# A change to a kernel

A Trainium2 kernel in Tile. Each change is traced through the code before it is run; then its result is given, and at the end why.

## The inputs

From the reference program:

~~~python
D_MODEL = 2048
BATCH = 1
SEQ = 256
DEPTH = 1
ML_HEADS = 8
ML_QK_DIM = D_MODEL // 2 // ML_HEADS
ML_V_DIM = D_MODEL // ML_HEADS
ML_QK_WIDTH = ML_HEADS * ML_QK_DIM
ML_WIDTH = ML_HEADS * ML_V_DIM
GATE_SOFTCAP = 15.0
DN_HEADS = 16
DN_HEAD_DIM = D_MODEL // DN_HEADS
DN_WIDTH = DN_HEADS * DN_HEAD_DIM
CONV_WIDTH = 4
CHUNK = 64
NORM_EPS = 1e-6
IN_SIZES = (ML_QK_WIDTH, ML_QK_WIDTH, ML_WIDTH, ML_WIDTH, ML_WIDTH, ML_HEADS, ML_HEADS,
            3 * DN_WIDTH, DN_WIDTH, DN_HEADS, DN_HEADS,
            D_MODEL, D_MODEL)
IN_DIM = sum(IN_SIZES)
OUT_DIM = ML_WIDTH + DN_WIDTH
MIX_WIDTH = D_MODEL
ATTN_HEAD_DIM = 64
ATTN_WIDTH = MIX_WIDTH // 2
ATTN_HEADS = ATTN_WIDTH // ATTN_HEAD_DIM
DILATION_PATTERNS = ((128, 1), (512, 4), (2048, 16))
QBLK = 128
GLA_WIDTH = MIX_WIDTH - ATTN_WIDTH
GLA_HEADS = 4
GLA_KEY_WIDTH = GLA_WIDTH // 2
GLA_HEAD_DK = GLA_KEY_WIDTH // GLA_HEADS
GLA_HEAD_DV = GLA_WIDTH // GLA_HEADS
GLA_GATE_RANK = 16
GLA_GATE_TAU = 16.0
def setup_inputs(seed=0):
    out = dict(first_inputs(seed))
    for name, value in second_inputs(seed + 1).items():
        if name != "x":
            out[name + "_2"] = value
    return out
def setup_inputs(seed=0):
    import zlib
    import numpy as np
    out = dict(_drawn_inputs(seed))
    spreads = {}
    factors = {'ml_i_bias': 46.945,
     'ml_norm_w': 6.756,
     'dn_norm_w': 3.417,
     'attn_norm_w_2': 3.099,
     'gla_gate_b_fwd_2': 4.585,
     'gla_gate_b_bwd_2': 4.789,
     'gla_norm_w_2': 6.306,
     'ffn_norm_w_2': 4.014,
     'final_norm_w_2': 7.942,
     'rel_bias_table_2': 2.883}
    for name, (base, spread) in spreads.items():
        noise = np.random.default_rng([zlib.crc32(name.encode()), seed]).standard_normal(out[name].shape)
        drawn = base * np.exp(spread * noise) if base else spread * noise
        out[name] = __import__('jax').numpy.asarray(drawn.astype(out[name].dtype))
    for name, factor in factors.items():
        out[name] = (out[name] * factor).astype(out[name].dtype)
    return out
~~~

## The kernel

This version passes the check below. Parts that the changes do not touch are left out, as marked.

~~~python
import math
from collections import deque
from contextlib import ExitStack
import numpy as np
import concourse.bass as bass
import concourse.tile as tile
from concourse import mybir
from concourse._compat import with_exitstack
F32 = mybir.dt.float32
F32R = mybir.dt.float32r
AF = mybir.ActivationFunctionType
ALU = mybir.AluOpType
AX = mybir.AxisListType
PSUM = bass.MemoryType.PSUM
DRAM = bass.MemoryType.DRAM
P = 128
D = 2048
S = 256
EPS = 1e-6
NEG = -1e30
MH, DH, AH, GH = 8, 16, 16, 4
HID = 5632
HALF = HID // 2
C_ID, C_TRIU, C_TRIL, C_MNEG, C_SEG, C_ONE = 0, 128, 256, 384, 512, 768
C_N = 770
V_NW, V_MLN, V_DNN, V_AN, V_GN, V_FN, V_GBF, V_GBB = 0, 16, 32, 33, 49, 57, 73, 77
V_N = 81
def _bucket(rel):
    nb = 16
    ret = np.where(rel > 0, nb, 0)
    n = np.abs(rel)
    me = nb // 2
    large = me + (np.log(np.maximum(n, 1) / me) / math.log(1024 / me) * (nb - me)).astype(np.int64)
    large = np.minimum(large, nb - 1)
    return ret + np.where(n < me, n, large)
# ... lines 36 to 51 left out
class Chunk:
    def __init__(self, src, width, nk, opnd, done, k0=0, narrow=False):
        self.src, self.width, self.nk, self.opnd, self.done, self.k0 = src, width, nk, opnd, done, k0
        self.narrow = narrow
        self.per = max(1, min(nk, 2048 // width))
        self.po = None
class Opnd:
    def __init__(self, n):
        self.t = [None] * n
        self.cols = [0] * n
    def ready(self, k):
        return self.cols[k] == 1
    def part(self, i, k, t):
        a, j = self.t[k][i], self.t[k][2]
        return a[:, j, :] if t is None else a[:, j, t * P:(t + 1) * P]
    def hi(self, k, t=None):
        return self.part(0, k, t)
    def lo(self, k, t=None):
        return self.part(1, k, t)
@with_exitstack
def kernel_body(ctx, tc, a, out, dbg=None):
    nc = tc.nc
    PE, V, A, G, SP = nc.tensor, nc.vector, nc.scalar, nc.gpsimd, nc.sync
    cst = ctx.enter_context(tc.tile_pool(name="cst", bufs=1))
    wp = ctx.enter_context(tc.tile_pool(name="wp", bufs=2))
    ap_ = ctx.enter_context(tc.tile_pool(name="act", bufs=1))
    pg = ctx.enter_context(tc.tile_pool(name="pg", bufs=21))
    hp_ = ctx.enter_context(tc.tile_pool(name="hp", bufs=4))
    mp = ctx.enter_context(tc.tile_pool(name="mp", bufs=4))
    vp = ctx.enter_context(tc.tile_pool(name="vp", bufs=2))
    sm = ctx.enter_context(tc.tile_pool(name="sm", bufs=2))
    pm = ctx.enter_context(tc.tile_pool(name="pm", bufs=4, space=PSUM))
    ps = ctx.enter_context(tc.tile_pool(name="ps", bufs=4, space=PSUM))
    dr = ctx.enter_context(tc.tile_pool(name="dr", bufs=1, space=DRAM))
    uid = [0]
    def nm(s):
        uid[0] += 1
        return f"{s}{uid[0]}"
    def page(dt=F32):
        return pg.tile([P, 1024], dt, tag="pg", name=nm("pg"))
    def half():
        return hp_.tile([P, 512], F32, tag="hp", name=nm("hp"))
    def m15():
        return mp.tile([P, 384], F32, tag="mp", name=nm("mp"))
    def bank():
        return ps.tile([P, 512], F32, tag="sp", name=nm("sp"))
    def small(n, tag, bufs=2, rows=P):
        return sm.tile([rows, n], F32, tag=tag, name=nm(tag), bufs=bufs)
    def v3(t, b):
        return t.rearrange("p (a b) -> p a b", b=b)
    def bc(x, n):
        return x.unsqueeze(2).to_broadcast([x.shape[0], x.shape[1], n])
    def mid(x, n):
        return x.unsqueeze(1).to_broadcast([x.shape[0], n, x.shape[1]])
    def mul(o, x, y):
        V.tensor_tensor(out=o, in0=x, in1=y, op=ALU.mult)
    def ts(o, x, s, op=ALU.mult):
        V.tensor_scalar(out=o, in0=x, scalar1=s, scalar2=None, op0=op)
    def ts2(o, x, s1, s2, op0, op1):
        V.tensor_scalar(out=o, in0=x, scalar1=s1, scalar2=s2, op0=op0, op1=op1)
    def stt(o, x, s, y, op0, op1):
        V.scalar_tensor_tensor(out=o, in0=x, scalar=s, in1=y, op0=op0, op1=op1)
    def act(o, x, f, **kw):
        A.activation(out=o, in_=x, func=f, **kw)
    def mm(o, l, r, start=True, stop=True):
        PE.matmul(o, l, r, start=start, stop=stop)
    con = cst.tile([P, C_N], F32, name="con")
    A.dma_start(out=con[:, :P], in_=a["consts"][:, :P])
# ... lines 120 to 124 left out
    one = con[:, C_ONE:C_ONE + 1]
    mhalf = cst.tile([P, 64], F32, name="mhalf")
    V.memset(mhalf, -0.5)
    def tr(o, x):
        n = x.shape[0]
        PE.transpose(o, x, ident[:n, :n])
    def rsq(o, x, n):
        G.tensor_tensor(out=o, in0=x, in1=mhalf[:x.shape[0], :n], op=ALU.pow)
    xv = a["x"].rearrange("b (t p) d -> p (b t) d", p=P)
    vr = cst.tile([P, 2, P], F32, name="vr")
    vm = cst.tile([V_N, P], F32, name="vm")
    cw = a["dn_conv_w"].rearrange("o j (b p) -> (o j b) p", p=P)
    def vec_load(nme, row, n):
        A.dma_start(out=vm[row:row + n, :], in_=a[nme].rearrange("o (k p) -> (o k) p", p=P))
    vec_load("norm_w", V_NW, 16)
    xin = [page() for _ in range(4)]
    def x_load(c):
        SP.dma_start(out=v3(xin[c], 512), in_=xv[:, :, c * 512:(c + 1) * 512])
    hb_ = cst.tile([P, 48], F32, name="hb_")
    def late_loads():
        for nme, row, n in (("ml_norm_w", V_MLN, 16), ("dn_norm_w", V_DNN, 1), ("attn_norm_w_2", V_AN, 16),
                            ("gla_norm_w_2", V_GN, 8), ("ffn_norm_w_2", V_FN, 16), ("gla_gate_b_fwd_2", V_GBF, 4),
                            ("gla_gate_b_bwd_2", V_GBB, 4)):
            vec_load(nme, row, n)
        A.dma_start(out=vr[:, 0, :], in_=cw[0:128])
        A.dma_start(out=vr[:64, 1, :], in_=cw[128:192])
        A.dma_start(out=con[:, P:], in_=a["consts"][:, P:])
        for nme, c0, n in (("ml_i_bias", 0, 8), ("ml_f_bias", 8, 8), ("dn_a_log", 16, 16), ("dn_dt_bias", 32, 16)):
            A.dma_start(out=hb_[:, c0:c0 + n], in_=a[nme].to_broadcast([P, n]))
    chunks = []
    pieces = []
    def add(ch):
        ci = len(chunks)
        chunks.append(ch)
        m = -(-ch.nk // ch.per)
        k = 0
        for i in range(m):
            n = (ch.nk - k + m - i - 1) // (m - i)
            pieces.append((ch, k, n))
            k += n
        return ci
    raw, split = {}, {}
    def load(i):
        if i >= len(pieces) or i in raw:
            return
        ch, k, n = pieces[i]
        w = wp.tile([P, 2048], F32, tag="wr", name=nm("wr"), bufs=3)
        wv = v3(w[:, :n * ch.width], ch.width)
        c = 0
        for src in ch.src:
            cw_ = src.shape[1]
            SP.dma_start(out=wv[:, :, c:c + cw_],
                         in_=src[(ch.k0 + k) * P:(ch.k0 + k + n) * P, :].rearrange("(k p) n -> p k n", p=P))
            c += cw_
        raw[i] = w
    def cut(i):
        if i >= len(pieces) or i in split:
            return
        ch, k, n = pieces[i]
        w = raw.pop(i)
        sz = n * ch.width
        h = wp.tile([P, 2048], F32R, tag="wh", name=nm("wh"))
        l = wp.tile([P, 2048], F32R, tag="wl", name=nm("wl"))
        A.copy(out=h[:, :sz], in_=w[:, :sz])
        V.tensor_tensor(out=l[:, :sz], in0=w[:, :sz], in1=h[:, :sz].bitcast(F32), op=ALU.subtract)
        split[i] = (v3(h[:, :sz], ch.width), v3(l[:, :sz], ch.width))
    sides = deque()
    def advance():
        for _ in range(len(sides)):
            g = sides.popleft()
            try:
                next(g)
                sides.append(g)
            except StopIteration:
                pass
    def run_stream():
        load(1)
        for i in range(len(pieces)):
            ch, k0, n = pieces[i]
            load(i + 2)
            cut(i)
            cut(i + 1)
            wh, wl = split.pop(i)
            if ch.po is None:
                ch.po = [pm.tile([P, 512], F32, tag="mm", name=nm("mm")) for _ in range(1 if ch.narrow else 2)]
            for j in range(n):
                k = k0 + j
                kk = ch.k0 + k
                while not ch.opnd.ready(kk):
                    assert sides, "operand never ready"
                    advance()
# ... lines 216 to 230 left out
            if k0 + n == ch.nk:
                g = ch.done(ch.po)
                if g is not None:
                    try:
                        next(g)
                        sides.append(g)
                    except StopIteration:
                        pass
        while sides:
            advance()
    def operand(nat, op, k0, kn, scale, hi, lo, j0=0):
        for j in range(0, kn, 2):
            b = bank()
            b3 = v3(b, S)
            w = min(2, kn - j)
            for q in range(w):
                for t in range(2):
                    tr(b3[:, q, t * P:(t + 1) * P], nat[:, t, (j + q) * P:(j + q + 1) * P])
            yield
            for q in range(w):
                h = hi[:, j0 + j + q, :]
                l = lo[:, j0 + j + q, :]
                sc = scale(j + q)
                if sc is None:
                    A.copy(out=h, in_=b3[:, q, :])
                    V.tensor_tensor(out=l, in0=b3[:, q, :], in1=h.bitcast(F32), op=ALU.subtract)
                else:
                    act(h, b3[:, q, :], AF.Copy, scale=sc)
                    stt(l, b3[:, q, :], sc, h.bitcast(F32), ALU.mult, ALU.subtract)
                op.t[k0 + j + q] = (hi, lo, j0 + j + q)
                op.cols[k0 + j + q] = 1
            yield
    vt = cst.tile([P, 192 + V_N], F32, name="vt")
    nwt = cst.tile([P, 16], F32, name="nwt")
    def conv_w(j, blk):
        return vt[:, j * 48 + blk:j * 48 + blk + 1]
    def vec(row):
        return vt[:, 192 + row:193 + row]
    def new_act():
        h = ap_.tile([P, 16, S], F32R, tag="ah", name=nm("ah"))
        l = ap_.tile([P, 16, S], F32R, tag="al", name=nm("al"))
        return h, l
# ... lines 273 to 283 left out
        V.tensor_copy(out=nwt, in_=b[:, 0:16])
# ... lines 285 to 291 left out
        V.tensor_copy(out=vt, in_=b[:, :192 + V_N])
# ... lines 293 to 296 left out
        V.tensor_reduce(out=ms, in_=v3(ssx, 4), axis=AX.X, op=ALU.add)
# ... lines 298 to 302 left out
    rstd = cst.tile([P, 2], F32, name="rstd")
    rstdh = cst.tile([P, 2], F32, name="rstdh")
    rstdq = cst.tile([P, 2], F32, name="rstdq")
    def evac(o, po, sc, w=512):
        act(o[:, 0, :], po[0][:, :w], AF.Copy, scale=sc[:, 0:1])
        ts(o[:, 1, :], po[1][:, :w], sc[:, 1:2])
# ... lines 309 to 313 left out
        V.reciprocal(out=d, in_=d)
# ... lines 315 to 321 left out
    beta = cst.tile([P, 32], F32, name="beta")
    ngam = cst.tile([P, 32], F32, name="ngam")
    egam = cst.tile([P, 32], F32, name="egam")
    kdec = cst.tile([P, 32], F32, name="kdec")
    gsc = dr.tile([32, P], F32, name="gsc")
    def turn(po, w, sc, o):
        x = m15()[:w, :S]
        A.copy(out=x, in_=po[0][:w, :S])
        yield
        b = bank()
        for t in range(2):
            tr(b[:, t * w:(t + 1) * w], x[:, t * P:(t + 1) * P])
        yield
        for t in range(2):
            ts(o[:, t, :], b[:, t * w:(t + 1) * w], sc[:, t:t + 1])
    def first_gates(po):
        n = cst.tile([P, 2, 48], F32, name="fg")
        yield from turn(po, 48, rstd, n)
        sides.append(ml_if(n[:, :, 32:48]))
        yield from dn_ba(n[:, :, 0:32])
    def dn_ba(n3):
# ... lines 343 to 346 left out
        V.reciprocal(out=beta, in_=e)
        x = small(32, "bax", 1)
        V.tensor_tensor(out=v3(x, 16), in0=n3[:, :, 16:32], in1=mid(hb_[:, 32:48], 2), op=ALU.add)
        ab = small(32, "baa", 1)
        act(ab, x, AF.Abs)
        act(ab, ab, AF.Exp, scale=-1.0)
# ... lines 353 to 362 left out
        b2 = bank()
# ... lines 364 to 367 left out
        V.tensor_tensor(out=kdec, in0=b2[:, 0:32], in1=ngam, op=ALU.add)
        act(kdec, kdec, AF.Exp)
        gm = small(32, "bagm", 1)
        V.tensor_copy(out=gm, in_=b[:, 0:32])
        yield
        b = bank()
        tr(b[:32, :P], gm)
        gt = small(P, "bagt", 1, rows=32)
        V.tensor_copy(out=gt, in_=b[:32, :P])
        SP.dma_start(out=gsc, in_=gt)
        yield
    def conv_chunk(po, blk, dst, key):
        n = page()
        n3 = v3(n, 512)
        evac(n3, po, rstd)
        yield
        c = page()
        c3 = v3(c, S)
        for hp in range(2):
            b = bank()
            b3 = v3(b, S)
            for q in range(2):
                for t in range(2):
                    tr(b3[:, q, t * P:(t + 1) * P], n3[:, t, (2 * hp + q) * P:(2 * hp + q + 1) * P])
            yield
            for q in range(2):
                h = 2 * hp + q
                act(c3[:, h, :], b3[:, q, :], AF.Copy, scale=conv_w(3, blk + h))
                for s in (1, 2, 3):
                    stt(c3[:, h, s:], b3[:, q, :S - s], conv_w(3 - s, blk + h), c3[:, h, s:], ALU.mult, ALU.add)
            yield
        th = page()
        act(th, c, AF.Tanh, scale=0.5)
        stt(c, th, 1.0, c, ALU.add, ALU.mult)
        dst[key] = c3
        yield
    opb = Opnd(16)
    def silu2(o, po, sch, w=512):
        for t in range(2):
            act(o[:, t, :], po[t][:, :w], AF.Tanh, scale=sch[:, t:t + 1])
        for t in range(2):
            stt(o[:, t, :], o[:, t, :], 1.0, po[t][:, :w], ALU.add, ALU.mult)
    def dn_z(po, st):
        z = page()
        z3 = v3(z, 512)
        silu2(z3, po, rstdh)
        st["z"] = z3
        yield
    def dn_group(g, st):
        gb = page()
        gb3 = v3(gb, P)
        src = bass.AP(tensor=gsc.tensor, offset=gsc[4 * g:4 * g + 1, :].offset, ap=[[0, P], [16 * P, 2], [1, 512]])
        G.dma_start(out=v3(gb, 512), in_=src)
        V.tensor_tensor(out=gb3, in0=gb3, in1=mid(mneg, 8), op=ALU.add)
        for u in range(8):
            col = (u // 4) * 16 + 4 * g + u % 4
            act(gb3[:, u, :], gb3[:, u, :], AF.Exp, bias=ngam[:, col:col + 1])
        while "k" not in st:
            yield
        kT = st["k"]
        lt = page()
        lt3 = v3(lt, P)
        for c in range(2):
            b = bank()
            for h in range(4):
                s = slice(c * P, (c + 1) * P)
                mm(v3(b, P)[:, h, :], kT[:, h, s], kT[:, h, s])
            yield
            mul(lt[:, c * 512:(c + 1) * 512], b, gb[:, c * 512:(c + 1) * 512])
        dg = page()
        mul(v3(dg, P), lt3, mid(ident, 8))
        n2 = small(16, "n2")
        V.tensor_reduce(out=n2[:, 8:16], in_=v3(dg, P), axis=AX.X, op=ALU.add)
        ts(n2[:, 8:16], n2[:, 8:16], 4 * EPS, ALU.add)
        rr = small(16, "rr")
        rsq(rr[:, 8:16], n2[:, 8:16], 8)
        yield
        cc = small(8, "cc")
        bt = beta.rearrange("p (c h) -> p c h", c=2)[:, :, 4 * g:4 * g + 4]
        mul(cc, rr[:, 8:16], rr[:, 8:16])
        mul(v3(cc, 4), v3(cc, 4), bt)
        ysc = small(8, "ysc")
        stt(ysc, n2[:, 8:16], 0.5, rr[:, 8:16], ALU.mult, ALU.mult)
        kd = kdec[:, 4 * g:4 * g + 4]
        mul(lt3, lt3, bc(cc, P))
        yield
        li = dr.tile([8, 4, 32, 32], F32, name=f"li{g}")
        xo = dr.tile([8, 4, 32, 32], F32, name=f"xo{g}")
        yo = dr.tile([8, 4, 32, 32], F32, name=f"yo{g}")
        for q in range(4):
            r = slice(32 * q, 32 * q + 32)
            G.dma_start(out=li[:, q, :, :].rearrange("u s t -> s u t"), in_=lt3[r, :, r])
        nb = page()[:32, :]
        n3 = v3(nb, 32)
        G.dma_start(out=nb, in_=li.rearrange("u q s t -> (u q) (s t)"))
        xb = page()[:32, :]
        x3 = v3(xb, 32)
# ... lines 465 to 468 left out
        G.memset(y, 0.0)
        x = half()
        xh3 = v3(x, 64)
        G.memset(x, 0.0)
        yield
        tp = page()[:32, :]
        for j in range(31):
            m_ = 31 - j
            t3 = tp[:, :m_ * (j + 1)].rearrange("p (a b) -> p a b", b=j + 1)
            mul(t3, n3[:, j, j + 1:32].unsqueeze(2).to_broadcast([32, m_, j + 1]),
                x3[:, j, 0:j + 1].unsqueeze(1).to_broadcast([32, m_, j + 1]))
            V.tensor_tensor(out=x3[:, j + 1:32, 0:j + 1], in0=x3[:, j + 1:32, 0:j + 1], in1=t3, op=ALU.subtract)
            if j % 4 == 3:
                yield
        V.tensor_copy(out=v3(tp, 32), in_=x3.rearrange("p a b -> p b a"))
        G.dma_start(out=xo.rearrange("u q s t -> (u q) (s t)"), in_=xb)
        G.dma_start(out=yo.rearrange("u q s t -> (u q) (s t)"), in_=tp)
        for q in range(4):
            r = slice(32 * q, 32 * q + 32)
            if q < 3:
                G.dma_start(out=xh3[r, :, 32 * (q % 2):32 * (q % 2) + 32], in_=xo[:, q, :, :].rearrange("u s t -> s u t"))
            G.dma_start(out=y3[r, :, r], in_=yo[:, q, :, :].rearrange("u s t -> s u t"))
        while "q" not in st:
            yield
        qT = st["q"]
        sq = page()
        act(sq, qT.rearrange("p a b -> p (a b)"), AF.Square)
        yield
        b = bank()
        sq3 = v3(sq, S)
        for c in range(2):
            for h in range(4):
                mm(b[:, c * 4 + h:c * 4 + h + 1], sq3[:, h, c * P:(c + 1) * P], one)
        yield
        ts(n2[:, 0:8], b[:, 0:8], 4 * EPS, ALU.add)
        rsq(rr[:, 0:8], n2[:, 0:8], 8)
        ke = page()
        ke3 = v3(ke, P)
        for c in range(2):
            b = bank()
            for h in range(4):
                s = slice(c * P, (c + 1) * P)
                mm(v3(b, P)[:, h, :], kT[:, h, s], qT[:, h, s])
            yield
            mul(ke[:, c * 512:(c + 1) * 512], b, gb[:, c * 512:(c + 1) * 512])
        m = half()
        m3 = v3(m, 64)
        def tile_mm(o, l, r_, row, col):
            PE.matmul(o, l, r_, start=True, stop=True, tile_position=(row, col))
        b = bank()
        for u in range(8):
# ... lines 520 to 526 left out
        b2 = bank()
# ... lines 528 to 540 left out
        V.tensor_copy(out=m[64:128, :], in_=b[64:128, :])
# ... lines 542 to 561 left out
        kn = half()
        b3 = bank()
# ... lines 564 to 575 left out
        A.copy(out=s1, in_=b)
# ... lines 577 to 581 left out
        A.copy(out=o[:, 0:512], in_=b0)
# ... lines 583 to 589 left out
        V.tensor_tensor(out=yy[:, 512:], in0=yy[:, 512:], in1=tmp, op=ALU.subtract)
# ... lines 591 to 606 left out
        V.tensor_tensor(out=o[:, 512:], in0=o[:, 512:], in1=b, op=ALU.add)
        sq = page()
        act(sq, o, AF.Square)
        so = small(8, "so")
        V.tensor_reduce(out=so, in_=v3(sq, P), axis=AX.X, op=ALU.add)
# ... lines 612 to 627 left out
        hi, lo = page(F32R), page(F32R)
        yield from operand(v3(o, 512), opb, 4 * g, 4, lambda j: vec(V_DNN), v3(hi, S), v3(lo, S))
    opa = Opnd(16)
    mem_ = cst.tile([P, 16], F32, name="mem_")
    aco = cst.tile([P, 16], F32, name="aco")
    msc = dr.tile([8, S], F32, name="msc")
    def ml_if(src):
        n = small(32, "if", 1)
        n3 = v3(n, 16)
        yield
        V.tensor_tensor(out=n3, in0=src, in1=mid(hb_[:, 0:16], 2), op=ALU.add)
        act(n, n, AF.Tanh, scale=1.0 / 15)
# ... lines 640 to 643 left out
        act(x, x, AF.Exp, scale=-1.0)
# ... lines 645 to 648 left out
        bi = bank()
# ... lines 650 to 658 left out
        V.tensor_copy(out=lf, in_=bf[:8, :S])
        V.tensor_tensor_scan(out=ff, data0=lf, data1=lf, initial=0.0, op0=ALU.add, op1=ALU.bypass)
        V.tensor_tensor(out=aa, in0=bi[:8, :S], in1=ff, op=ALU.subtract)
        V.tensor_tensor_scan(out=gg, data0=aa, data1=aa, initial=0.0, op0=ALU.max, op1=ALU.max)
        V.tensor_tensor(out=ff, in0=ff, in1=gg, op=ALU.add)
        ts(gg, gg, -1.0)
        SP.dma_start(out=msc, in_=gg)
# ... lines 666 to 671 left out
        V.tensor_copy(out=aco, in_=b[:, 0:16])
        act(mem_, b[:, 16:32], AF.Exp, scale=-1.0)
        yield
    def to_T(po, sc, dst, key):
        n = page()
        n3 = v3(n, 512)
        evac(n3, po, sc)
        yield
        c = page()
        c3 = v3(c, S)
        for hp in range(2):
            b = bank()
            b3 = v3(b, S)
            for q in range(2):
                for t in range(2):
                    tr(b3[:, q, t * P:(t + 1) * P], n3[:, t, (2 * hp + q) * P:(2 * hp + q + 1) * P])
            yield
            if hp:
                V.tensor_copy(out=c[:, 512:], in_=b)
            else:
                A.copy(out=c[:, :512], in_=b)
        dst[key] = c3
        yield
    def ml_v(po, st):
        x = vp.tile([P, 4, 257], F32, tag="vx", name=nm("vx"))
        for t in range(2):
            o = x[:, 2 * t:2 * t + 2, 0:256]
            if t:
                ts(o, v3(po[t], 256), rstd[:, t:t + 1])
            else:
                act(o, v3(po[t], 256), AF.Copy, scale=rstd[:, t:t + 1])
        V.memset(x[:, :, 256:257], 1.0)
        st["v"] = x
        yield
    def ml_o(po, st):
        o = page()
        o3 = v3(o, 512)
        for t in range(2):
            act(o3[:, t, :], po[t], AF.Tanh, scale=rstdh[:, t:t + 1])
        st["o"] = o
        yield
    def ml_z(po, st):
        z = page()
        silu2(v3(z, 512), po, rstdh)
        o = st["o"]
        stt(z, o, 1.0, z, ALU.add, ALU.mult)
        st["g"] = z
        yield
# ... lines 720 to 723 left out
        gb = gst["gb"]
# ... lines 725 to 761 left out
        V.tensor_tensor(out=v3(den, 2), in0=v3(den, 2), in1=v3(mem_, 8)[:, :, 2 * p:2 * p + 2], op=ALU.max)
        V.reciprocal(out=den, in_=den)
# ... lines 764 to 781 left out
        hi, lo = page(F32R), page(F32R)
# ... lines 783 to 785 left out
    hw = [None] * 4
    ssh = cst.tile([P, 8], F32, name="ssh")
    ssw = cst.tile([P, 8], F32, name="ssw")
    rf = cst.tile([P, 2], F32, name="rf")
    p2 = cst.tile([P, 2], F32, name="p2")
    p2h = cst.tile([P, 2], F32, name="p2h")
    p2a = cst.tile([P, 2], F32, name="p2a")
    p2g = cst.tile([P, 2], F32, name="p2g")
    st_y = {"n": 0}
    def y_gate(po, key, st):
        t_ = page()
        for t in range(2):
            act(v3(t_, 512)[:, t, :], po[t], AF.Tanh, scale=rstdh[:, t:t + 1])
        st[key] = t_
        yield
    def y_b(po, n, st):
        xr = page()
        G.dma_start(out=v3(xr, 512), in_=xv[:, :, n * 512:(n + 1) * 512])
        fb = half()
        G.dma_start(out=fb, in_=a["final_norm_w"].unsqueeze(0)[:, n * 512:(n + 1) * 512].to_broadcast([P, 512]))
        g = v3(st["gb"], 512)
        for t in range(2):
            stt(g[:, t, :], g[:, t, :], 1.0, po[t], ALU.add, ALU.mult)
        st["x"], st["fb"] = xr, fb
        yield
    def y_a(po, n, st):
# ... lines 812 to 815 left out
        ga, gb, xr, fb = st["ga"], st["gb"], st["x"], st["fb"]
        V.tensor_tensor(out=ga, in0=ga, in1=gb, op=ALU.add)
# ... lines 818 to 824 left out
        hw[n] = h
# ... lines 826 to 850 left out
        yield from operand(v3(h, 512), op2, 4 * n, 4, lambda j: vec(V_AN + 4 * n + j), act2["t"][0], act2["t"][1], 4 * n)
    def y_gate_last(po, key, st):
        yield from y_gate(po, key, st)
        st_y["gates"] = True
    opm = Opnd(16)
    zsc = dr.tile([16, 512], F32, name="zsc")
    def bias_rows():
        oh = hp_.tile([32, 512], F32, tag="hp", name="oh")
        lc = hp_.tile([16, 512], F32, tag="hp", name="lc")
        tb = small(16, "tb", 1, rows=32)
        G.dma_start(out=oh, in_=a["tables"][0:32, :])
        G.dma_start(out=lc, in_=a["tables"][32:48, :])
        G.dma_start(out=tb, in_=a["rel_bias_table_2"])
# ... lines 864 to 867 left out
        V.tensor_tensor(out=lc, in0=b[:16, :], in1=lc, op=ALU.add)
        G.dma_start(out=zsc, in_=lc)
        yield
    def at_v(po, dst, key):
        n = page()
        evac(v3(n, 512), po, p2)
        dst[key] = v3(n, 512)
        yield
    def at_group(g, st):
        while "v" not in st or "k" not in st or "q" not in st:
            yield
        q, k, v = st["q"], st["k"], st["v"]
        o = page()
        o4 = o.rearrange("p (t h d) -> p t h d", t=2, h=8)
        for h in range(8):
            head = 8 * g + h
            bi = m15()
            z = zsc[head:head + 1, :]
            G.dma_start(out=bi, in_=bass.AP(tensor=z.tensor, offset=z.offset, ap=[[1, P], [1, 384]]))
            r = slice(64 * (h % 2), 64 * (h % 2) + 64)
            b = bank()
            for i in range(2):
                t = 1 - i
                mm(b[:, i * S:(i + 1) * S], q[r, h // 2, t * P:(t + 1) * P], k[r, h // 2, :])
            yield
            s = half()
            ov = bass.AP(tensor=bi.tensor, offset=bi.offset + 383, ap=[list(bi.ap[0]), [-P, 2], [-1, S]])
            V.tensor_tensor(out=v3(s, S), in0=v3(b, S), in1=ov, op=ALU.add)
            mx = small(2, "mx")
            V.tensor_reduce(out=mx, in_=v3(s, S), axis=AX.X, op=ALU.max, negate=True)
            if h % 2 == 0:
                sums = small(4, "sums")
            for i in range(2):
                t = 1 - i
                c = (h % 2) + 2 * t
                act(s[:, i * S:(i + 1) * S], s[:, i * S:(i + 1) * S], AF.Exp, bias=mx[:, i:i + 1],
                    accum_out=sums[:, c:c + 1])
            yield
            b = bank()
            b3 = v3(b, S)
            for i in range(2):
                t = 1 - i
                for kt in range(2):
                    tr(b3[:, kt, t * P:(t + 1) * P], s[:, i * S + kt * P:i * S + (kt + 1) * P])
            yield
            pt = half()
            A.copy(out=pt, in_=b)
            yield
            if h % 2 == 0:
                bo = bank()
                bo4 = bo[:, 0:256].rearrange("p (t h d) -> p t h d", t=2, h=2)
            for t in range(2):
                for kt in range(2):
                    mm(bo4[:, t, h % 2, :], v3(pt, S)[:, kt, t * P:(t + 1) * P], v[:, kt, h * 64:(h + 1) * 64],
                       start=(kt == 0), stop=(kt == 1))
            if h % 2 == 1:
                yield
                V.reciprocal(out=sums, in_=sums)
                for t in range(2):
                    mul(o4[:, t, h - 1:h + 1, :], bo4[:, t, :, :], bc(sums[:, 2 * t:2 * t + 2], 64))
        if dbg is not None and "at" in dbg:
            G.dma_start(out=dbg["at"].rearrange("(t p) d -> p t d", p=P)[:, :, g * 512:(g + 1) * 512], in_=v3(o, 512))
        yield
        hi, lo = page(F32R), page(F32R)
        yield from operand(v3(o, 512), opm, 4 * g, 4, lambda j: None, v3(hi, S), v3(lo, S))
    gst = {}
    def gla_lr(po):
        n = small(64, "glr", 1)
        n3 = v3(n, 32)
        yield from turn(po, 32, p2, n3)
        gw = page()[:16, :]
        for i, nme in enumerate(("gla_gate_w_fwd_2", "gla_gate_w_bwd_2")):
            G.dma_start(out=gw[:, i * 512:(i + 1) * 512], in_=a[nme].rearrange("o r c -> (o r) c"))
        yield
        lr = []
        for i in range(2):
            b = bank()
            for t in range(2):
                tr(b[:16, t * P:(t + 1) * P], n3[:, t, i * 16:(i + 1) * 16])
            l_ = m15()[:16, :S]
            V.tensor_copy(out=l_, in_=b[:16, :S])
            lr.append(l_)
        yield
        gst["G"] = []
        for i in range(2):
            x = page()
            e = page()
            for hp in range(2):
                b = bank()
                for q in range(2):
                    h = 2 * hp + q
                    mm(b[:, q * S:(q + 1) * S], gw[:, i * 512 + h * P:i * 512 + (h + 1) * P], lr[i])
                yield
                for q in range(2):
                    h = 2 * hp + q
                    act(x[:, h * S:(h + 1) * S], b[:, q * S:(q + 1) * S], AF.Identity,
                        bias=vec((V_GBB if i else V_GBF) + h))
            act(e, x, AF.Abs)
            act(e, e, AF.Exp, scale=-1.0)
            act(e, e, AF.Ln, bias=1.0)
            stt(x, x, 0.0, e, ALU.min, ALU.subtract)
            yield
            for h in range(4):
                s_ = slice(h * S, (h + 1) * S)
                if i:
                    r0, r1 = e[:, s_], x[:, s_]
                    V.tensor_tensor_scan(out=r0[:, ::-1], data0=seg, data1=r1[:, ::-1], initial=0.0,
                                         op0=ALU.mult, op1=ALU.add)
                else:
                    V.tensor_tensor_scan(out=e[:, s_], data0=seg, data1=x[:, s_], initial=0.0,
                                         op0=ALU.mult, op1=ALU.add)
            gst["G"].append(v3(e, S))
            yield
    def gla_v(po, i):
        n = page()
        evac(v3(n, 512), po, p2)
        gst[f"v{i}"] = n
        yield
# ... lines 986 to 1061 left out
    def gla_r(po, i):
        s = page()
        s3 = v3(s, 512)
        silu2(s3, po, p2h)
        while "f" not in gst:
            yield
        f = gst["f"]
        o = v3(gst["o"][i], 512)
        for t in range(2):
            for q in range(2):
                c = slice(q * 256, (q + 1) * 256)
                stt(o[:, t, c], o[:, t, c], f[:, t * 4 + 2 * i + q:t * 4 + 2 * i + q + 1], s3[:, t, c], ALU.mult, ALU.mult)
        if dbg is not None and "gl" in dbg:
            G.dma_start(out=dbg["gl"].rearrange("(t p) d -> p t d", p=P)[:, :, i * 512:(i + 1) * 512], in_=o)
        yield
        hi, lo = page(F32R), page(F32R)
        yield from operand(o, opm, 8 + 4 * i, 4, lambda j: vec(V_GN + 4 * i + j), v3(hi, S), v3(lo, S))
    op3 = Opnd(16)
    act3 = {}
    ss3 = cst.tile([P, 8], F32, name="ss3")
    r3 = cst.tile([P, 2], F32, name="r3")
    r3h = cst.tile([P, 2], F32, name="r3h")
    sc3 = cst.tile([P, 2], F32, name="sc3")
# ... lines 1085 to 1106 left out
    gate = {}
    def ff_gate(po, key, w):
        s = page()
        s3 = v3(s[:, :2 * w], w)
        silu2(s3, po, r3h, w)
        gate[key] = s3
        yield
    def ff_up(po, key, w, hf, k0):
        s3 = gate.pop(key)
        for t in range(2):
            stt(s3[:, t, :], po[t][:, :w], sc3[:, t:t + 1], s3[:, t, :], ALU.mult, ALU.mult)
        yield
        hi, lo = page(F32R), page(F32R)
        yield from operand(s3, opf[hf], k0, w // P, lambda j: None, v3(hi, S), v3(lo, S))
    ss4 = cst.tile([P, 8], F32, name="ss4")
    fin = {}
    def ff_down(po, n, hf):
# ... lines 1124 to 1127 left out
        if hf == 1:
            jk = half()
            for t in range(2):
                act(jk, h[:, t, :], AF.Square, accum_out=ss4[:, t * 4 + n:t * 4 + n + 1])
            if n % 2 == 0:
                fin["p"] = page()
            fb = fin["p"][:, (n % 2) * 512:(n % 2) * 512 + 512]
            G.dma_start(out=fb, in_=a["final_norm_w_2"].unsqueeze(0)[:, n * 512:(n + 1) * 512].to_broadcast([P, 512]))
            fin[n] = fb
            if n == 3:
                m_ = small(2, "ms2")
                V.tensor_reduce(out=m_, in_=v3(ss4, 4), axis=AX.X, op=ALU.add)
                ts2(m_, m_, 1.0 / D, EPS, ALU.mult, ALU.add)
                r4 = small(2, "r4")
                rsq(r4, m_, 2)
                ov = out.rearrange("b (t p) d -> p (b t) d", p=P)
                for q in range(4):
                    hq = v3(hw[q], 512)
                    for t in range(2):
                        stt(hq[:, t, :], hq[:, t, :], r4[:, t:t + 1], fin[q], ALU.mult, ALU.mult)
                    SP.dma_start(out=ov[:, :, q * 512:(q + 1) * 512], in_=hq)
    w1 = a["w_in"].rearrange("o k n -> (o k) n")
    wo = a["w_out"].rearrange("o k n -> (o k) n")
    w2 = a["w_in_2"].rearrange("o k n -> (o k) n")
# ... lines 1152 to 1155 left out
    def with_side(gen, *more):
        def done(po):
            for m_ in more:
                sides.append(m_)
            return gen(po)
        return done
    def c1(col, done, w=512):
        add(Chunk([w1[:, col:col + w]], w, 16, op1, done))
    for g in range(4):
        st = {}
        base = 8208 + 512 * g
        if g == 0:
            add(Chunk([w1[:, 16400:16432], w1[:, 8192:8208]], 48, 16, op1, first_gates, narrow=True))
        c1(base, lambda po, st=st, g=g: (sides.append(dn_group(g, st)), conv_chunk(po, 4 * g, st, "q"))[1])
        c1(base + 2048, lambda po, st=st, g=g: conv_chunk(po, 16 + 4 * g, st, "k"))
        c1(base + 4096, lambda po, st=st, g=g: conv_chunk(po, 32 + 4 * g, st, "v"))
        c1(base + 6144, lambda po, st=st: dn_z(po, st))
    for G4 in range(2):
        gs = {}
        def ml_q(po, gs=gs, G4=G4):
            gb = page()
            gs["gb"] = gb
            src = bass.AP(tensor=msc.tensor, offset=msc[4 * G4:4 * G4 + 1, :].offset, ap=[[0, P], [1, 1024]])
            G.dma_start(out=gb, in_=src)
            return to_T(po, rstdq, gs, "q")
# ... lines 1181 to 1187 left out
    for n in range(4):
        st = {}
# ... lines 1190 to 1193 left out
        add(Chunk([wo[0:2048, c]], 512, 16, opa, lambda po, st=st, n=n: y_a(po, n, st)))
    def c2(col, done, w=512):
        add(Chunk([w2[:, col:col + w]], w, 16, op2, done))
    c2(3072, lambda po: (sides.append(bias_rows()), to_T(po, p2g, gst, "q"))[1])
    c2(3584, lambda po: to_T(po, p2, gst, "k"))
    add(Chunk([w2[:, 6144:6176]], 32, 16, op2, gla_lr, narrow=True))
    c2(4096, lambda po: gla_v(po, 0))
    c2(4608, lambda po: (sides.append(gla_heads()), gla_v(po, 1))[1])
    for g in range(2):
        st = {}
        c2(512 * g, lambda po, st=st: to_T(po, p2a, st, "q"))
        c2(1024 + 512 * g, lambda po, st=st: to_T(po, p2, st, "k"))
        c2(2048 + 512 * g, lambda po, st=st, g=g: (sides.append(at_group(g, st)), at_v(po, st, "v"))[1])
    for i in range(2):
        c2(5120 + 512 * i, lambda po, i=i: gla_r(po, i))
    for n in range(4):
        add(Chunk([wo2[:, n * 512:(n + 1) * 512]], 512, 16, opm, lambda po, n=n: mix_out(po, n)))
    for hf in range(2):
        off = 0
# ... lines 1213 to 1223 left out
_INS = ["x", "norm_w", "w_in", "ml_i_bias", "ml_f_bias", "ml_norm_w", "dn_conv_w", "dn_a_log", "dn_dt_bias",
# ... lines 1225 to 1227 left out
def kernel(**inputs):
# ... lines 1229 to 1236 left out
    for key, arr in arrays.items():
        args[key[3:-5]] = nc.dram_tensor(key, arr.shape, mybir.dt.from_np(arr.dtype), kind="ExternalInput").ap()
    out = nc.dram_tensor("out_0_dram", (1, S, D), F32, kind="ExternalOutput").ap()
    with tile.TileContext(nc) as tc:
        kernel_body(tc, args, out)
    r = run_bass_kernel_spmd(nc, [arrays], core_ids=[0])
    return r.results[0]["out_0_dram"]
~~~

## The check

Each version is built for the chip and then run in the instruction-level simulator with its race detector on. The run must end, and the outputs must be finite and agree with the reference within bounds. A version can fail by a data race, a semaphore race, a deadlock, NaN or inf, wrong values, a read of memory that it has not written, or a refusal by the build. The simulator fills memory that was never written with NaN and refuses most reads of bytes that still belong to an earlier tile. Tile gives a tile its slot at its first write; tiles of one tag take their slots in the order in which the code first writes them, while other ready work may be reordered; a deadlock over slots is found when the kernel is built.

## Change 1, to the kernel above

~~~diff
--- before.py
+++ after.py
@@ -478,7 +478,7 @@
             mul(t3, n3[:, j, j + 1:32].unsqueeze(2).to_broadcast([32, m_, j + 1]),
                 x3[:, j, 0:j + 1].unsqueeze(1).to_broadcast([32, m_, j + 1]))
             V.tensor_tensor(out=x3[:, j + 1:32, 0:j + 1], in0=x3[:, j + 1:32, 0:j + 1], in1=t3, op=ALU.subtract)
-            if j % 4 == 3:
+            if j % 2 == 1:
                 yield
         V.tensor_copy(out=v3(tp, 32), in_=x3.rearrange("p a b -> p b a"))
         G.dma_start(out=xo.rearrange("u q s t -> (u q) (s t)"), in_=xb)
@@ -877,59 +877,57 @@
         while "v" not in st or "k" not in st or "q" not in st:
             yield
         q, k, v = st["q"], st["k"], st["v"]
-        o = page()
-        o4 = o.rearrange("p (t h d) -> p t h d", t=2, h=8)
-        for h in range(8):
-            head = 8 * g + h
-            bi = m15()
-            z = zsc[head:head + 1, :]
-            G.dma_start(out=bi, in_=bass.AP(tensor=z.tensor, offset=z.offset, ap=[[1, P], [1, 384]]))
-            r = slice(64 * (h % 2), 64 * (h % 2) + 64)
+        hi, lo = page(F32R), page(F32R)
+        hi3, lo3 = v3(hi, S), v3(lo, S)
+        for b2 in range(4):
+            sums = small(4, "sums")
+            pts = []
+            for h in range(2):
+                head = 8 * g + 2 * b2 + h
+                bi = m15()
+                z = zsc[head:head + 1, :]
+                G.dma_start(out=bi, in_=bass.AP(tensor=z.tensor, offset=z.offset, ap=[[1, P], [1, 384]]))
+                r = slice(64 * h, 64 * h + 64)
+                b = bank()
+                for i in range(2):
+                    t = 1 - i
+                    mm(b[:, i * S:(i + 1) * S], q[r, b2, t * P:(t + 1) * P], k[r, b2, :])
+                yield
+                s = half()
+                ov = bass.AP(tensor=bi.tensor, offset=bi.offset + 383, ap=[list(bi.ap[0]), [-P, 2], [-1, S]])
+                V.tensor_tensor(out=v3(s, S), in0=v3(b, S), in1=ov, op=ALU.add)
+                mx = small(2, "mx")
+                V.tensor_reduce(out=mx, in_=v3(s, S), axis=AX.X, op=ALU.max, negate=True)
+                for i in range(2):
+                    act(s[:, i * S:(i + 1) * S], s[:, i * S:(i + 1) * S], AF.Exp, bias=mx[:, i:i + 1],
+                        accum_out=sums[:, 2 * h + i:2 * h + i + 1])
+                yield
+                V.reciprocal(out=sums[:, 2 * h:2 * h + 2], in_=sums[:, 2 * h:2 * h + 2])
+                for i in range(2):
+                    ts(s[:, i * S:(i + 1) * S], s[:, i * S:(i + 1) * S], sums[:, 2 * h + i:2 * h + i + 1])
+                b = bank()
+                b3 = v3(b, S)
+                for i in range(2):
+                    t = 1 - i
+                    for kt in range(2):
+                        tr(b3[:, kt, t * P:(t + 1) * P], s[:, i * S + kt * P:i * S + (kt + 1) * P])
+                yield
+                pt = half()
+                A.copy(out=pt, in_=b)
+                pts.append(v3(pt, S))
+                yield
             b = bank()
-            for i in range(2):
-                t = 1 - i
-                mm(b[:, i * S:(i + 1) * S], q[r, h // 2, t * P:(t + 1) * P], k[r, h // 2, :])
-            yield
-            s = half()
-            ov = bass.AP(tensor=bi.tensor, offset=bi.offset + 383, ap=[list(bi.ap[0]), [-P, 2], [-1, S]])
-            V.tensor_tensor(out=v3(s, S), in0=v3(b, S), in1=ov, op=ALU.add)
-            mx = small(2, "mx")
-            V.tensor_reduce(out=mx, in_=v3(s, S), axis=AX.X, op=ALU.max, negate=True)
-            if h % 2 == 0:
-                sums = small(4, "sums")
-            for i in range(2):
-                t = 1 - i
-                c = (h % 2) + 2 * t
-                act(s[:, i * S:(i + 1) * S], s[:, i * S:(i + 1) * S], AF.Exp, bias=mx[:, i:i + 1],
-                    accum_out=sums[:, c:c + 1])
-            yield
-            b = bank()
-            b3 = v3(b, S)
-            for i in range(2):
-                t = 1 - i
-                for kt in range(2):
-                    tr(b3[:, kt, t * P:(t + 1) * P], s[:, i * S + kt * P:i * S + (kt + 1) * P])
-            yield
-            pt = half()
-            A.copy(out=pt, in_=b)
-            yield
-            if h % 2 == 0:
-                bo = bank()
-                bo4 = bo[:, 0:256].rearrange("p (t h d) -> p t h d", t=2, h=2)
-            for t in range(2):
-                for kt in range(2):
-                    mm(bo4[:, t, h % 2, :], v3(pt, S)[:, kt, t * P:(t + 1) * P], v[:, kt, h * 64:(h + 1) * 64],
-                       start=(kt == 0), stop=(kt == 1))
-            if h % 2 == 1:
-                yield
-                V.reciprocal(out=sums, in_=sums)
-                for t in range(2):
-                    mul(o4[:, t, h - 1:h + 1, :], bo4[:, t, :, :], bc(sums[:, 2 * t:2 * t + 2], 64))
-        if dbg is not None and "at" in dbg:
-            G.dma_start(out=dbg["at"].rearrange("(t p) d -> p t d", p=P)[:, :, g * 512:(g + 1) * 512], in_=v3(o, 512))
-        yield
-        hi, lo = page(F32R), page(F32R)
-        yield from operand(v3(o, 512), opm, 4 * g, 4, lambda j: None, v3(hi, S), v3(lo, S))
+            for kt in range(2):
+                for h in range(2):
+                    c = 64 * h
+                    PE.matmul(b[c:c + 64, :S], v[:, kt, (2 * b2 + h) * 64:(2 * b2 + h + 1) * 64], pts[h][:, kt, :],
+                              start=(kt == 0), stop=(kt == 1), tile_position=(0, c))
+            yield
+            A.copy(out=hi3[:, b2, :], in_=b[:, :S])
+            V.tensor_tensor(out=lo3[:, b2, :], in0=b[:, :S], in1=hi3[:, b2, :].bitcast(F32), op=ALU.subtract)
+            opm.t[4 * g + b2] = (hi3, lo3, b2)
+            opm.cols[4 * g + b2] = 1
+            yield
     gst = {}
     def gla_lr(po):
         n = small(64, "glr", 1)
@@ -1129,23 +1127,28 @@
             jk = half()
             for t in range(2):
                 act(jk, h[:, t, :], AF.Square, accum_out=ss4[:, t * 4 + n:t * 4 + n + 1])
-            if n % 2 == 0:
-                fin["p"] = page()
-            fb = fin["p"][:, (n % 2) * 512:(n % 2) * 512 + 512]
+            fb = half()
             G.dma_start(out=fb, in_=a["final_norm_w_2"].unsqueeze(0)[:, n * 512:(n + 1) * 512].to_broadcast([P, 512]))
-            fin[n] = fb
-            if n == 3:
-                m_ = small(2, "ms2")
-                V.tensor_reduce(out=m_, in_=v3(ss4, 4), axis=AX.X, op=ALU.add)
-                ts2(m_, m_, 1.0 / D, EPS, ALU.mult, ALU.add)
-                r4 = small(2, "r4")
-                rsq(r4, m_, 2)
-                ov = out.rearrange("b (t p) d -> p (b t) d", p=P)
-                for q in range(4):
-                    hq = v3(hw[q], 512)
-                    for t in range(2):
-                        stt(hq[:, t, :], hq[:, t, :], r4[:, t:t + 1], fin[q], ALU.mult, ALU.mult)
-                    SP.dma_start(out=ov[:, :, q * 512:(q + 1) * 512], in_=hq)
+            if n < 3:
+                yield
+                mul(h, h, mid(fb, 2))
+                return
+            m_ = small(2, "ms2")
+            V.tensor_reduce(out=m_, in_=v3(ss4, 4), axis=AX.X, op=ALU.add)
+            ts2(m_, m_, 1.0 / D, EPS, ALU.mult, ALU.add)
+            r4 = small(2, "r4")
+            rsq(r4, m_, 2)
+            ov = out.rearrange("b (t p) d -> p (b t) d", p=P)
+            for q in range(4):
+                hq = v3(hw[q], 512)
+                for t in range(2):
+                    if q == 3:
+                        stt(hq[:, t, :], hq[:, t, :], r4[:, t:t + 1], fb, ALU.mult, ALU.mult)
+                    elif t == 0 and q != 1:
+                        act(hq[:, t, :], hq[:, t, :], AF.Copy, scale=r4[:, t:t + 1])
+                    else:
+                        ts(hq[:, t, :], hq[:, t, :], r4[:, t:t + 1])
+                    (SP if t else A).dma_start(out=ov[:, t, q * 512:(q + 1) * 512], in_=hq[:, t, :])
     w1 = a["w_in"].rearrange("o k n -> (o k) n")
     wo = a["w_out"].rearrange("o k n -> (o k) n")
     w2 = a["w_in_2"].rearrange("o k n -> (o k) n")
@@ -1164,9 +1167,9 @@
     for g in range(4):
         st = {}
         base = 8208 + 512 * g
+        c1(base, lambda po, st=st, g=g: (sides.append(dn_group(g, st)), conv_chunk(po, 4 * g, st, "q"))[1])
         if g == 0:
             add(Chunk([w1[:, 16400:16432], w1[:, 8192:8208]], 48, 16, op1, first_gates, narrow=True))
-        c1(base, lambda po, st=st, g=g: (sides.append(dn_group(g, st)), conv_chunk(po, 4 * g, st, "q"))[1])
         c1(base + 2048, lambda po, st=st, g=g: conv_chunk(po, 16 + 4 * g, st, "k"))
         c1(base + 4096, lambda po, st=st, g=g: conv_chunk(po, 32 + 4 * g, st, "v"))
         c1(base + 6144, lambda po, st=st: dn_z(po, st))
@@ -1201,9 +1204,9 @@
     c2(4608, lambda po: (sides.append(gla_heads()), gla_v(po, 1))[1])
     for g in range(2):
         st = {}
+        c2(2048 + 512 * g, lambda po, st=st, g=g: (sides.append(at_group(g, st)), at_v(po, st, "v"))[1])
         c2(512 * g, lambda po, st=st: to_T(po, p2a, st, "q"))
         c2(1024 + 512 * g, lambda po, st=st: to_T(po, p2, st, "k"))
-        c2(2048 + 512 * g, lambda po, st=st, g=g: (sides.append(at_group(g, st)), at_v(po, st, "v"))[1])
     for i in range(2):
         c2(5120 + 512 * i, lambda po, i=i: gla_r(po, i))
     for n in range(4):
~~~

### Trace

1. The hunks, in the diff's order.
- `dn_group`: the `yield` in the 31-trip loop moves from `j % 4 == 3` to `j % 2 == 1`. Buffers are unchanged; only the interleaving with other generators changes.
- `at_group`: rewritten. Tags "sums", "mp", "hp", "sp", "pg" and "mx" are used; the softmax is normalised before the transposes; the output is built transposed with `tile_position=(0, c)`; `opm` is filled directly.
- `ff_down`: `fb` becomes a `half()`; a `yield` and a `mul` are added for n < 3; the last scaling goes on V and A, and the stores go per t on SP and A.
- First chunk loop: the g = 0 "q" chunk moves ahead of the `first_gates` chunk.
- Attention chunk loop: "v" moves ahead of "q" and "k", and takes the `sides.append(at_group(g, st))` with it.

2. The `dn_group` yields. Before, yields came at j = 3, 7, ..., 27 (seven). Now they come at j = 1, 3, ..., 29 (fifteen). The trips j = 0, 15 and 30 keep the same statements: `mul` into t3 of `m_*(j+1)` = 31, 256 and 31 elements, at most 256 of 1024, then the subtract. The tiles `tp`, `n3` and `x3` belong to this generator, so nobody else writes them between yields. They live longer in page terms: eight extra rounds. Whether that crowds 21 pages depends on `advance` calls in the left-out part of `run_stream`. The arithmetic is unaffected.

3. `at_group`, scores. For b2 = 0, h = 0: head 8g, r = 0:64, `q[r, 0, ...]`. For b2 = 3, h = 1: head 8g + 7, r = 64:128, block 3. These are the old `h // 2` and `64 * (h % 2)`. Slot i holds t = 1 - i, and `mx[:, i:i+1]` and `sums[:, 2h+i]` both go by i. The reciprocal is taken on `2h:2h+2`, whose two columns were written by the two `accum_out`s just before. Head 1 writes columns 2 and 3 and reads only those. `ts` scales rows of s by their own sum, the same factor as the old multiplication after the product. Each column is written before it is read.

4. `at_group`, product. Is the column tiling legal? lhsT is `v[:, kt, 64 cols]`, K = 128, M = 64; rhs is `pts[h][:, kt, :]`, N = 256; the output is partitions c:c+64 with c = 0 or 64, 1 KiB of one 2 KiB bank. The tile position column matches the start partition. The order is (kt0,h0), (kt0,h1), (kt1,h0), (kt1,h1), with two groups open in one bank. Does the second start clear the first's bits? The Trainium skill's PSUM page limits the clear to the bank times the quadrants written; h0 covers quadrants 0-1 and h1 quadrants 2-3, so both groups survive. Both have row tile 0, so the warning about different row tiles does not apply. The output is [2 heads x 64, 256 tokens], which is the transposed operand block 4g + b2. `A.copy` and the subtract fill hi and lo before `opm.cols` is set. This is sound.

5. "hp" slots in `at_group`: pt of head 0 is now held while s and pt of head 1 are taken. For one group two of four are needed at once (pt0 and s1, then pt0 and pt1). A second group or another user of "hp" in the same rounds could press on this; `gla_heads` is left out, so nothing is concluded.

6. `ff_down`. `fb` is [P, 512], `mid(fb, 2)` is [P, 2, 512], and h has the same shape. At n = 3 the last part scales q = 0..2 by r4 only and q = 3 by r4 and fb. The muls of n = 0..2 must come earlier in the code than the last part; they run at the next `advance`. The n = 2 mul needs one `advance` during the n = 3 chunk, and those lines of `run_stream` are left out. The squares are accumulated before the mul, in the right order. Stores on SP and A go to disjoint slices of `out`.

7. The moved "v" chunk. `at_group(g)` still spins on `"v" not in st or "k" not in st or "q" not in st`, so being appended earlier does no harm to q, k or v. `zsc` is read only after that spin, and `bias_rows` was appended at chunk c2(3072), many chunks before. This closes.

8. The moved g = 0 "q" chunk. What does `dn_group(0)` read before its first spin? Its opening statements are `gb = page()`, then `G.dma_start(out=v3(gb, 512), in_=src)` with src over `gsc[4 * g:...]`, then an add of mneg, then eight `act(..., AF.Exp, bias=ngam[:, col:col + 1])`. Only afterwards comes `while "k" not in st`. So `gsc` and `ngam` must have been written by then. The visible writer of `gsc` is `SP.dma_start(out=gsc, in_=gt)` at the end of `dn_ba`, which `first_gates` reaches by `yield from` after `turn`.

9. Order in the old code: chunk 0 is gates, and its done starts `first_gates`; during the 16 k-steps of chunk 1 (q) it can advance; `dn_group(0)` is appended only at the end of chunk 1.

10. Order in the new code. End of chunk 0: the lambda evaluates `sides.append(dn_group(0, st))`, then returns `conv_chunk`; `next(g)` runs it to its first yield and appends it. The deque is [..., dn_group(0), conv_chunk]. `first_gates` does not exist yet: its PSUM input is chunk 1's 16 k-steps. Could the left-out lines of `run_stream` put off every `advance` until after chunk 1? Suppose they do. End of chunk 1: `next(g)` runs `first_gates` only to the first `yield` of `turn`, right after `A.copy(out=x, ...)`, and it is appended at the back: [dn_group(0), conv_chunk, first_gates]. The next `advance` does `g = sides.popleft()` and steps `dn_group(0)` first, which emits the read of `gsc` and the eight reads of `ngam`. `first_gates` still has two more resumes inside `turn` (transposes, then the `ts` pair) before `dn_ba` even starts, and `dn_ba` has to get through its own bank, transpose and copy. So on every schedule of `advance` calls the read is emitted before the write.

11. Does dependency tracking rescue it? Dependencies follow the traced order of accesses. A read traced before the only write becomes a write-after-read: the write waits for the read. No edge makes the gb load wait for the store of gt. `gsc` is [32, P] in DRAM, bufs=1, never filled before, and row 0 onward is read with strides 16*P and 1. `ngam`, a `cst` tile, is likewise written in the gate path (part of `dn_ba` is left out, but it depends on the b banks of that same function, fed by `turn`). Thus the first access to `gsc` is a read of bytes nobody wrote. If it were let through, NaN would enter gb, `lt` and every output, but the unwritten read comes first.

12. Weighing. Steps 2, 3, 4 and 7 close. Steps 5 and 6 leave only possibilities that hang on unseen lines. Step 10 is certain: `dn_group(0)` reads `gsc` and `ngam` ahead of `dn_ba`'s writes. The forecast is a failure by a read of memory never written, met early in the kernel, with NaN as its later consequence.

Verdict before the run: it reads memory that it has not written, or goes out of bounds (chance of passing: 3 in 100).

### Result

The version produced NaN or inf.

~~~text
NonfiniteError: gsc_112 has 131072 nan elements, 100%
~~~

## Trying a fix

Step 10 found it. `gsc_112` is the DRAM tile `gsc`; 131072 is the element count of the `gb` load, 128 x 2 x 512, all NaN. The repair must trace `dn_ba`'s writes first; restoring the gates chunk's place also keeps the proven order of early `rstd` and `vt` readers.

~~~diff
--- before.py
+++ after.py
@@ -1168,7 +1168,7 @@
         st = {}
         base = 8208 + 512 * g
-        c1(base, lambda po, st=st, g=g: (sides.append(dn_group(g, st)), conv_chunk(po, 4 * g, st, "q"))[1])
         if g == 0:
             add(Chunk([w1[:, 16400:16432], w1[:, 8192:8208]], 48, 16, op1, first_gates, narrow=True))
+        c1(base, lambda po, st=st, g=g: (sides.append(dn_group(g, st)), conv_chunk(po, 4 * g, st, "q"))[1])
         c1(base + 2048, lambda po, st=st, g=g: conv_chunk(po, 16 + 4 * g, st, "k"))
         c1(base + 4096, lambda po, st=st, g=g: conv_chunk(po, 32 + 4 * g, st, "v"))
~~~

With the gates chunk first, `first_gates` starts a whole chunk before `dn_group(0)` is appended, as in the passing kernel, so `gsc` and `ngam` are written first. The other hunks stay and have not been tested past this point. The eight extra yields may crowd the 21 pages, and the n = 2 `mul` in `ff_down` needs an `advance` during the last chunk. Both look likely to hold. Chance of passing: 84 in 100.

The patched version passed the check.

The pass confirms that gates before the "q" chunk is enough for the `gsc` read, and the other hunks held together, though none was run alone; nothing was run on a chip. The patch cures the fault and gives up only the moved "q" chunk. That `dn_ba` gets as far as its store before `dn_group(0)` is first stepped depends on `advance` calls in left-out lines of `run_stream`; the try inferred it from the passing kernel. A spin in `dn_group` before its `gb` load, on a flag set after the `gsc` store, is another place for the repair. The try's remark on "early `rstd` and `vt` readers" rests on left-out lines: the writer of `rstd` is not printed, and no need for that order is shown.

## Why change 1 failed

For the data of one tile, Tile makes an access wait only for accesses emitted before it, so a read emitted ahead of the sole write gets no edge to that write. This follows from the emission order of the code, and the stated NaN fill makes it visible. In the passing kernel `first_gates` was the chunk before, so it was already in `sides` and could advance while the "q" chunk was multiplied. A chip would be harmed too, since the same program loads leftover DRAM bytes into the decay factors (not run).

The trace in hindsight. The fault was found, but the trace misjudged how it would be reported. Step 10 decided it. Step 11 is false in "the unwritten read comes first": the check reported the NaN elements of the load itself. Step 12 repeats it, with NaN as the "later consequence". Step 12 is also false in counting step 2 among the steps that close: step 2 left the crowding of the 21 pages to unseen lines, and both versions, with the extra yields, got past the build, where a deadlock over slots is found. Steps 5 and 6 rested on left-out lines, and step 6 was open after the first result; the patched version keeps both pieces of code and passes, so neither fails this check there. The `ngam` writer is left out, and the failing message settles only the `gsc` read.

To carry over. When chunks or generators are reordered, list what each generator reads, above all before its first spin, and check that every tile among those reads, in DRAM or on chip, has its write emitted earlier in the new order or is guarded by a flag set after the write.
